# A change to a kernel

A Trainium2 kernel in Tile. Each change is traced through the code before it is run; then its result is given, and at the end why.

## The inputs

From the reference program:

~~~python
D_MODEL = 1024
BATCH = 1
SEQ = 512
DEPTH = 1
CHUNK = 128
RET_HEADS = 4
RET_DK = 128
RET_DV = 256
RET_QK_W = RET_HEADS * RET_DK
RET_V_W = RET_HEADS * RET_DV
SGU_GROUPS = 4
SGU_W = 1024
SGU_GW = SGU_W // SGU_GROUPS
D_FF = 2816
CONV_W = 3
ROPE_BASE = 10000.0
EPS = 1e-6
IN_SPLITS = (RET_QK_W, RET_QK_W, RET_V_W, RET_V_W, SGU_W, SGU_W, D_MODEL, D_MODEL)
IN_W = sum(IN_SPLITS)
kernel_name = "hybrid_retention_sgu_convffn_block"
_drawn_inputs = setup_inputs
def setup_inputs(seed: int = 0) -> dict:
    key = jax.random.key(seed)
    ks = jax.random.split(key, 20)
    f32 = jnp.float32
    nrm = lambda k, shape, s: jax.random.normal(k, shape, f32) * s
    gamma0 = 1.0 - 2.0 ** (-5.0 - np.arange(RET_HEADS, dtype=np.float32))
    logit0 = jnp.asarray(np.log(gamma0) - np.log1p(-gamma0), f32)
    return {
        "x": nrm(ks[0], (BATCH, SEQ, D_MODEL), 1.0),
        "g_pre_mix": 1.0 + nrm(ks[1], (D_MODEL,), 0.05),
        "w_in": nrm(ks[2], (D_MODEL, IN_W), D_MODEL ** -0.5),
        "ret_decay_logit": logit0[None, :] + nrm(ks[3], (2, RET_HEADS), 0.1),
        "sgu_ln_g": 1.0 + nrm(ks[4], (SGU_W,), 0.05),
        "sgu_ln_b": nrm(ks[5], (SGU_W,), 0.02),
        "w_spatial": nrm(ks[6], (SGU_GROUPS, CHUNK, CHUNK), CHUNK ** -0.5),
        "b_spatial": nrm(ks[7], (SGU_GROUPS, CHUNK), 0.02),
        "w_ret_o": nrm(ks[8], (RET_V_W, D_MODEL), RET_V_W ** -0.5),
        "w_sgu_o": nrm(ks[9], (SGU_W, D_MODEL), SGU_W ** -0.5),
        "w_out": nrm(ks[10], (D_MODEL, D_MODEL), D_MODEL ** -0.5),
        "g_post_mix": 1.0 + nrm(ks[11], (D_MODEL,), 0.05),
        "g_pre_ffn": 1.0 + nrm(ks[12], (D_MODEL,), 0.05),
        "w_up": nrm(ks[13], (D_MODEL, 2 * D_FF), D_MODEL ** -0.5),
        "conv_w": nrm(ks[14], (CONV_W, 2 * D_FF), CONV_W ** -0.5),
        "conv_b": nrm(ks[15], (2 * D_FF,), 0.02),
        "w_down": nrm(ks[16], (D_FF, D_MODEL), D_FF ** -0.5),
        "g_post_ffn": 1.0 + nrm(ks[17], (D_MODEL,), 0.05),
    }
def setup_inputs(seed=0):
    import zlib
    import numpy as np
    out = dict(_drawn_inputs(seed))
    spreads = {}
    factors = {'sgu_ln_b': 4.193, 'b_spatial': 4.633, 'conv_b': 3.396}
    for name, (base, spread) in spreads.items():
        noise = np.random.default_rng([zlib.crc32(name.encode()), seed]).standard_normal(out[name].shape)
        drawn = base * np.exp(spread * noise) if base else spread * noise
        out[name] = __import__('jax').numpy.asarray(drawn.astype(out[name].dtype))
    for name, factor in factors.items():
        out[name] = (out[name] * factor).astype(out[name].dtype)
    return out
~~~

## The kernel

This version passes the check below. Parts that the changes do not touch are left out, as marked.

~~~python
from contextlib import ExitStack
import numpy as np
import concourse.bass as bass
import concourse.tile as tile
from concourse import mybir
from concourse.masks import make_identity
from concourse._compat import with_exitstack
F32 = mybir.dt.float32
F32R = mybir.dt.float32r
AF = mybir.ActivationFunctionType
ALU = mybir.AluOpType
P = 128
D = 1024
S = 512
NT = S // P
KD = D // P
DFF = 2816
NF = DFF // P
H = 4
DK = 128
DV = 256
EPS = 1e-6
NW = 146
U0, GATE0, GATE1 = 32, 40, 72
LOOK = 4
NBLK = 76
WARM = 18
RES_OUT = 6
DOWN0 = NW - NF
DP = 9
WHOLE = NF - 2 * DP
EAGER = 7
PRE, FFNG, LNG, LNB = 0, 8, 16, 24
CW, CB = 32, 32 + 3 * 2 * NF
NPAR = CB + 2 * NF
@with_exitstack
def tile_block(ctx: ExitStack, tc, xT, x, wall, par, cs, decay, wsp, bsp, gpost, gffn, out):
    nc = tc.nc
    sb = ctx.enter_context(tc.tile_pool(name="sb", bufs=1))
    pp = ctx.enter_context(tc.tile_pool(name="pp", bufs=8, space=bass.MemoryType.PSUM))
    dp_ = ctx.enter_context(tc.tile_pool(name="dp", bufs=1, space=bass.MemoryType.DRAM))
    uid = [0]
    def nm(s):
        uid[0] += 1
        return f"{s}_{uid[0]}"
    def blk(dt=F32, n="blk", shape=(P, S)):
        return sb.tile(list(shape), dt, tag="blk", bufs=NBLK, name=nm(n))
    def tmp(n="tmp", shape=(P, S)):
        return sb.tile(list(shape), F32, tag="tmp", bufs=6, name=nm(n))
    def halves(n):
        return [blk(n=n), blk(n=n)]
    def small(n, w, bufs=2):
        return sb.tile([P, w], F32, tag=n, bufs=bufs, name=nm(n))
    def ps(shape=(P, S)):
        return pp.tile(list(shape), F32, tag="ps", name=nm("ps"))
    def const(n, shape):
        return sb.tile(list(shape), F32, tag=n, bufs=1, name=n)
    def copy(o, i):
        nc.scalar.activation(out=o, in_=i, func=AF.Copy)
    def as32(t):
        return t.bitcast(F32)
    def split(hi, lo, src):
        copy(hi, src)
        nc.vector.tensor_sub(lo, src, as32(hi))
    RES1 = NW - 22 - 44
    RES0 = RES1 - RES_OUT
    units = []
    i = 0
    while i < NW:
        pair = [(f, i) for f in ("B11", "B21", "T1", "T2", "T3", "T4", "B22")]
        if U0 <= i < GATE0:
            units += pair
            i += 2
        elif GATE0 <= i < GATE1:
            units += pair[:4] + [("blk", i + 2)] + pair[4:] + [("blk", i + 3)]
            i += 4
        elif i == DOWN0:
            for _ in range(2):
                pairs = [[("q", i + j), ("t", i + j)] for j in range(DP)]
                whole = [[("blk", i + DP)], [("blk", i + DP + 1)]]
                for u in pairs[:4] + whole[:1] + pairs[4:6] + whole[1:] + pairs[6:] if i == DOWN0 else pairs + whole:
                    units += u
                i += DP + WHOLE // 2
        else:
            units.append(("blk", i))
            i += 1
    w_ready, w_pos, w_held, w_raw = {}, [0, 0], [0], {}
    def raw_tile():
        return sb.tile([P, 1024], F32, tag="raw", bufs=4, name=nm("raw"))
    def slot(n, at=0, w=1024):
        return sb.tile([P, 1088], F32R, tag="w4", bufs=9, name=nm(n))[:, at : at + w]
    def w_block(i):
        raw = raw_tile() if i else raw0
        resident = RES0 <= i < RES1
        if i > 0:
            nc.sync.dma_start(raw, wall[i])
        if resident:
            hi, lo = [], []
            for c in range(2):
                h_, l_ = blk(F32R, "wh"), blk(F32R, "wl")
                split(h_, l_, raw[:, c * S : (c + 1) * S])
                hi.append(h_)
                lo.append(l_)
        else:
            at = 48 if i >= DOWN0 else 0
            hi, lo = slot("wh", at), slot("wl", at)
            if i == 0:
                pieces = [slice(0, P), slice(P, S), slice(S, 2 * S)]
                for f in pieces:
                    if f.start:
                        nc.sync.dma_start(raw[:, f], wall[i, :, f])
                    (nc.vector.tensor_copy if f.start == 0 else copy)(hi[:, f], raw[:, f])
                for f in pieces:
                    nc.vector.tensor_sub(lo[:, f], raw[:, f], as32(hi[:, f]))
            else:
                split(hi, lo, raw)
        return hi, lo
    def w_form(form, i):
        if form == "B11":
            a, b = raw_tile(), raw_tile()
            nc.sync.dma_start(a, wall[i])
            nc.sync.dma_start(b, wall[i + 1])
            w_raw["B11"], w_raw["B12"] = a[:, :S], a[:, S:]
            w_raw["B22"], w_raw["B21"] = b[:, :S], b[:, S:]
        elif form == "T1":
            t = raw_tile()
            w_raw["T1"], w_raw["T2"], w_raw["T3"], w_raw["T4"] = t[:, :S], t[:, S:], w_raw["B12"], t[:, S:]
            nc.vector.tensor_add(w_raw["T1"], w_raw["B11"], w_raw["B12"])
            nc.vector.tensor_add(w_raw["T3"], w_raw["B12"], w_raw["B22"])
            nc.gpsimd.tensor_tensor(out=w_raw["T2"], in0=w_raw["T1"], in1=w_raw["B22"], op=ALU.add)
        elif form == "T4":
            nc.gpsimd.tensor_tensor(out=w_raw["T4"], in0=w_raw["T2"], in1=w_raw["B21"], op=ALU.add)
        w = slot("wf", 16)
        split(w[:, :S], w[:, S:], w_raw[form])
        return w[:, :S], w[:, S:]
    def w_down(form, i):
        if form == "q":
            raw = w_raw["q"] = raw_tile()
            nc.sync.dma_start(raw, wall[i])
            raw = raw[:, : 3 * 256]
        else:
            b, raw = w_raw["q"], raw_tile()
            two = "p (n c) -> p n c"
            nc.vector.tensor_tensor(
                out=raw[:, :512].rearrange(two, n=2), in0=b[:, :512].rearrange(two, n=2),
                in1=b[:, None, 768:].to_broadcast([P, 2, 256]), op=ALU.add,
            )
            nc.vector.tensor_add(raw[:, 512:768], raw[:, :256], b[:, 256:512])
            nc.vector.tensor_add(raw[:, 768:], raw[:, 512:768], b[:, 512:768])
        w = 768 if form == "q" else 1024
        hi, lo = slot("dh", 48, w), slot("dl", 48, w)
        split(hi, lo, raw)
        return hi, lo
    def w_unit(u):
        return w_block(u[1]) if u[0] == "blk" else w_down(*u) if u[0] in "qt" else w_form(*u)
    def w_size(u):
        return 2 if u[0] in ("blk", "q", "t") else 1
    def w_get(look=LOOK):
        i = w_pos[0]
        w_pos[0] += 1
        room = 2 * look + (2 if w_size(units[i]) == 2 else 0)
        n = sum(w_size(u) for u in units[i : w_pos[1]])
        while w_pos[1] < len(units) and (w_pos[1] <= i or n + w_size(units[w_pos[1]]) <= max(room, 9 if look == LOOK else 0)):
            u = units[w_pos[1]]
            w_ready[w_pos[1]] = w_unit(u)
            w_pos[1] += 1
            n += w_size(u)
        return w_ready.pop(i)
    def mm3(o, ah, al, bh, bl, start, stop):
        nc.tensor.matmul(o, ah, bh, start=start, stop=False)
        nc.tensor.matmul(o, ah, bl, start=False, stop=False)
        nc.tensor.matmul(o, al, bh, start=False, stop=stop)
    part = const("part", [P, NPAR])
    nc.scalar.dma_start(part, par)
    raw0 = raw_tile()
    nc.scalar.dma_start(raw0[:, 0:P], wall[0, :, 0:P])
    wact = const("wact", [P, 16])
    warm = blk(n="warm", shape=(P, P))
    nc.vector.memset(warm, 0.0)
    w16 = warm.bitcast(mybir.dt.bfloat16)
    copy(wact, warm[:, 0:16])
    def col(i):
        return part[:, i : i + 1]
    xh, xl, xg = [], [], {}
    def load_x(k):
        t = tmp("xT")
        nc.sync.dma_start(t, xT[k])
        h_, l_ = blk(F32R, "xh"), blk(F32R, "xl")
        nc.scalar.activation(out=h_, in_=t, func=AF.Copy, scale=col(PRE + k))
        xh.append(h_)
        xl.append(l_)
        return t
    def x_low(k, t):
        nc.vector.scalar_tensor_tensor(
            out=xl[k], in0=t, scalar=col(PRE + k), in1=as32(xh[k]), op0=ALU.mult, op1=ALU.subtract
        )
    def x_scaled(k, t):
        xg[k] = blk(n="xg")
        nc.scalar.activation(out=xg[k], in_=t, func=AF.Copy, scale=col(PRE + k))
    hold = raw_tile()
    nc.vector.memset(hold[:, 0:16], 0.0)
    qk = [ps() for _ in range(8)]
    for _ in range(WARM):
        nc.tensor.matmul(qk[7][:, 0 : 2 * P], w16[:, 0:P], w16, start=True, stop=True)
    xts = []
    for k in range(KD):
        xt = load_x(k)
        xts.append(xt)
        if k:
            x_low(k, xt)
        if k == 2:
            copy(hold[:, 0:16], as32(xl[1])[:, 0:16])
        wh, wl = w_get(1 if k < 4 else LOOK)
        if k == 0:
            x_low(k, xt)
            for a, b in ((wh, xh), (wl, xh), (wh, xl)):
                for m in range(8):
                    nc.tensor.matmul(
                        qk[m], a[:, m * P : (m + 1) * P], b[0], start=a is wh and b is xh, stop=False
                    )
            continue
        if k > 1 and (k - 2) % 4 < 2:
            x_scaled(k - 2, xts[k - 2])
        for m in range(8):
            c = slice(m * P, (m + 1) * P)
            mm3(qk[m], wh[:, c], wl[:, c], xh[k], xl[k], False, k == KD - 1)
    T0, T1 = slice(0, 256), slice(256, 512)
    forms = {n: [] for n in ("S1", "S2", "S3", "S4")}
    def x_forms(k):
        a, b = xg[k], xg[k + 4]
        s_ = blk(n="xs")
        nc.vector.tensor_sub(s_[:, T0], a[:, T1], b[:, T1])
        nc.vector.tensor_sub(s_[:, T1], s_[:, T0], a[:, T0])
        nc.vector.tensor_sub(a[:, T0], a[:, T0], a[:, T1])
        nc.vector.tensor_add(a[:, T1], b[:, T0], s_[:, T1])
        for names, s_ in (("S1", "S2"), s_), (("S3", "S4"), a):
            h_, l_ = blk(F32R, "sh"), blk(F32R, "sl")
            split(h_, l_, s_)
            for n, t in zip(names, (T0, T1)):
                forms[n].append((h_[:, t], l_[:, t]))
    ident = const("ident", [P, P])
    make_identity(nc, ident)
    ones = const("ones", [P, P])
    nc.gpsimd.memset(ones, 1.0)
    wst = blk(n="wst")
    nhalf = const("nhalf", [P, 16])
    nc.gpsimd.memset(nhalf, -0.5)
    def rsqrt(o, v, scale, w):
        t = small("rs", 16, 4)
        nc.gpsimd.tensor_scalar(
            out=t[:, :w], in0=v, scalar1=scale, scalar2=EPS, op0=ALU.mult, op1=ALU.add
        )
        nc.gpsimd.tensor_tensor(out=o, in0=t[:, :w], in1=nhalf[:, :w], op=ALU.pow)
    ss = const("ss", [P, 16])
    for t in range(NT):
        for n in range(2):
            xt = blk(n="x0")
            nc.sync.dma_start(xt, x[t, :, n * S : (n + 1) * S])
            nc.scalar.activation(
                out=xt, in_=xt, func=AF.Square, accum_out=ss[:, 4 * n + t : 4 * n + t + 1]
            )
    nc.vector.tensor_add(ss[:, :NT], ss[:, :NT], ss[:, NT : 2 * NT])
    rstd = const("rstd", [P, NT])
    rsqrt(rstd, ss[:, :NT], 1.0 / D, NT)
    for k in range(2):
        x_forms(k)
    lgt = const("lgt", [P, 8])
    nc.gpsimd.dma_start(lgt, decay.rearrange("a h -> (a h)")[None, :].to_broadcast([P, 8]))
    la, lb, lc, lg = (const(n, [P, 8]) for n in ("la", "lb", "lc", "lg"))
    v = nc.vector
    v.tensor_scalar(out=la, in0=lgt, scalar1=-1.0, scalar2=None, op0=ALU.mult)
    v.tensor_tensor(out=la, in0=la, in1=lgt, op=ALU.min)
    nc.scalar.activation(out=la, in_=la, func=AF.Exp)
# ... lines 274 to 288 left out
    raw = []
# ... lines 290 to 305 left out
    rbc = blk(n="rbc")
# ... lines 307 to 312 left out
    v.tensor_mul(sinr, sinr, rbc)
    def iota(o, pattern, base, mult):
        nc.gpsimd.iota(
            o, pattern=pattern, base=base, channel_multiplier=mult,
            allow_small_or_imprecise_dtypes=True,
        )
    (dp, dn), (xp, xn) = halves("dd"), halves("xx")
    def clip(o, i, op):
        v.tensor_scalar(out=o, in0=i, scalar1=0.0, scalar2=None, op0=op)
# ... lines 322 to 337 left out
    def powers(o, p, n, h):
        v.tensor_scalar(out=o, in0=p, scalar1=lg[:, h : h + 1], scalar2=None, op0=ALU.mult)
        v.scalar_tensor_tensor(
            out=o, in0=n, scalar=lg[:, 4 + h : 5 + h], in1=o, op0=ALU.mult, op1=ALU.add
        )
        nc.scalar.activation(out=o, in_=o, func=AF.Exp)
        return o
    def rotary(m):
        a, b = blk(n="rot"), tmp("rb")
        v.tensor_mul(a, raw[m], cosr)
        v.tensor_mul(b[0:64], raw[m][64:128], sinr[64:128])
        v.tensor_mul(b[64:128], raw[m][0:64], sinr[0:64])
        v.tensor_add(a, a, b)
        return a
    def parts(src, n):
        h_, l_ = blk(F32R, n), blk(F32R, n)
        split(h_, l_, src)
        return h_, l_
    hd = {}
    def prep(h):
        k = rotary(4 + h)
        kp = parts(k, "k")
        q = rotary(h)
        qp = parts(q, "q")
        xi = powers(tmp("xi"), xp, xn, h)
        v.tensor_mul(q, q, xi)
        hd[h] = [qp, kp, parts(q, "qx"), k]
    def k_rows(h):
        k = hd[h][3]
        p = ps()
        for t in range(NT):
            nc.tensor.transpose(p[:, t * P : (t + 1) * P], k[:, t * P : (t + 1) * P], ident)
        kt = tmp("kt")
        v.tensor_mul(
            kt.rearrange("p (t d) -> p t d", t=NT),
            p.rearrange("p (t d) -> p t d", t=NT),
            zt[:, h, :, None].to_broadcast([P, NT, P]),
        )
        hd[h][3] = parts(kt, "kz")
# ... lines 377 to 390 left out
    def v_evac(acc, nh):
        for t in range(NT):
            h_, l_ = blk(F32R, "vh"), blk(F32R, "vl")
            nc.scalar.activation(out=h_, in_=acc[t], func=AF.Copy, scale=rstd[:, t : t + 1])
            v.scalar_tensor_tensor(
                out=l_, in0=acc[t], scalar=rstd[:, t : t + 1], in1=as32(h_),
                op0=ALU.mult, op1=ALU.subtract,
            )
            vh[t, nh], vl[t, nh] = h_, l_
# ... lines 400 to 422 left out
    def states(h):
        nh, e = h // 2, slice((h % 2) * DV, (h % 2 + 1) * DV)
        kh, kl = hd[h][3]
        s = ps()
        for d in range(2):
            for i in range(2):
                t = 2 * d + i
                c = slice(t * P, (t + 1) * P)
                mm3(s[:, d * DV : (d + 1) * DV], kh[:, c], kl[:, c], vh[t, nh][:, e], vl[t, nh][:, e],
                    i == 0, i == 1)
        return parts(s, "st")
# ... lines 434 to 469 left out
    def sv_evac(acc, nh):
        for t in range(NT):
            z = blk(n="sv")
            nc.scalar.activation(
                out=z, in_=acc[t], func=AF.Gelu_apprx_tanh, scale=rstd[:, t : t + 1]
            )
            v.bn_stats(out=sst[:, t, nh, :], in_=z)
            svz[t, nh] = z
        if nh == 1:
            for t in range(NT):
                v.bn_aggr(out=smv[:, t, :], in_=sst[:, t].rearrange("p a b -> p (a b)"))
            rsqrt(srstd, smv[:, :, 1], 1.0, NT)
    def sv_norm():
        for t in range(NT):
            for q in range(2):
                z = svz[t, q]
                v.tensor_scalar(
                    out=z, in0=z, scalar1=smv[:, t, 0:1], scalar2=srstd[:, t : t + 1],
                    op0=ALU.subtract, op1=ALU.mult,
                )
    ogh, ogl = [], []
    def transposed(src, hi, lo):
        for f in range(4):
            p = ps()
            for t in range(NT):
                nc.tensor.transpose(p[:, t * P : (t + 1) * P], src[t][:, f * P : (f + 1) * P], ident)
            h_, l_ = blk(F32R, "gh"), blk(F32R, "gl")
            split(h_, l_, p)
            hi.append(h_)
            lo.append(l_)
    def g_evac(acc, nh):
        for t in range(NT):
            g = tmp("g")
            nc.scalar.activation(out=g, in_=acc[t], func=AF.Silu, scale=rstd[:, t : t + 1])
            v.tensor_mul(o_sb[t, nh], o_sb[t, nh], g)
        transposed([o_sb[t, nh] for t in range(NT)], ogh, ogl)
    for h in range(H):
# ... lines 507 to 515 left out
        for _ in gen:
            pass
        (v_evac, sv_evac, sv_evac, g_evac)[h](acc, (1, 0, 1, 0)[h])
    for n, acc in enumerate(t_group()):
        if n < 2:
            for k in (n + 2, n + 6):
                t = tmp("xT")
                nc.gpsimd.dma_start(t, xT[k])
                x_scaled(k, t)
            x_forms(n + 2)
    sv_norm()
    g_evac(acc, 1)
    def f_block(ah, al, n, between=None):
        wh, wl = w_get()
        o = ps()
        for k in range(n):
            if between and k == n // 2:
                between()
            c = slice(k * P, (k + 1) * P)
            mm3(o, wh[:, c], wl[:, c], ah[k], al[k], k == 0, k == n - 1)
        return o
    class Pair:
        def __init__(self, func, alloc):
            self.func, self.t = func, [alloc(), alloc()]
            self.b = [ps() for _ in range(3)]
        def product(self, b, act, first, w=None):
            wh, wl = w or w_get()
            o = self.b[b][:, T0]
            for k in range(4):
                c = slice(k * P, (k + 1) * P)
                h_, l_ = act(k)
                for n, (w_, a_) in enumerate(((wh, h_), (wh, l_), (wl, h_))):
                    nc.tensor.matmul(
                        o, w_[:, c], a_, start=first and k == n == 0, stop=k == 3 and n == 2,
                        skip_group_check=True,
                    )
            return o
        @staticmethod
        def x(first, t):
            return lambda k: (xh[first + k][:, t], xl[first + k][:, t])
        @staticmethod
        def s(n):
            return lambda k: forms[n][k]
        def part1(self):
            c0, c1 = self.t
            o = self.product(0, self.x(0, T0), True)
            copy(c0[:, T0], o)
            o = self.product(1, self.x(4, T0), True)
            v.tensor_add(c0[:, T0], o, c0[:, T0])
            self.product(2, self.s("S1"), True)
            o = self.product(0, self.s("S2"), False)
            copy(c1[:, T0], o)
            v.tensor_mul(c0[:, T0], c0[:, T0], rbc[:, T0])
        def part2(self):
            c0, c1 = self.t
            o = self.product(0, self.s("S3"), False)
            copy(c1[:, T1], o)
            v.tensor_sub(c1[:, T1], self.b[2][:, T0], c1[:, T1])
            self.w = w_get(), w_get()
        def part3(self):
            c0, c1 = self.t
            o = self.product(0, self.x(4, T1), False, self.w[0])
            v.tensor_mul(c0[:, T1], o, rbc[:, T1])
            nc.scalar.activation(out=c0, in_=c0, func=self.func)
            o = self.product(2, self.s("S4"), False, self.w[1])
            v.tensor_sub(c1[:, T0], o, c1[:, T0])
            v.tensor_mul(c1, c1, rbc)
            nc.scalar.activation(out=c1, in_=c1, func=self.func)
    nc.sync.dma_start(wst, wsp)
    bst = blk(n="bst")
    nc.gpsimd.dma_start(bst, bsp.rearrange("g p -> (g p)")[None, :].to_broadcast([P, S]))
    rw = ps()
    nc.tensor.matmul(rw, ones, wst, start=True, stop=True)
    rws = blk(n="rws")
    copy(rws, rw)
    uT, late = [], None
    for j in range(KD // 2):
        p = Pair(AF.Gelu_apprx_tanh, lambda: blk(n="u"))
        p.part1()
        if late:
            late.part3()
        p.part2()
        late = p
        uT += p.t
    yh, yl = [], []
    def mix(j):
        gs = slice((j // 2) * P, (j // 2 + 1) * P)
        add = tmp("add", (P, P))
        v.scalar_tensor_tensor(
            out=add, in0=rws[:, gs], scalar=col(LNB + j), in1=bst[:, gs],
            op0=ALU.mult, op1=ALU.add,
        )
        o = ps()
        for t in range(NT):
# ... lines 610 to 615 left out
            )
        m = tmp("mix")
        v.scalar_tensor_tensor(
            out=m.rearrange("p (t q) -> p t q", t=NT),
            in0=o.rearrange("p (t q) -> p t q", t=NT),
            scalar=col(LNG + j),
            in1=add[:, None, :].to_broadcast([P, NT, P]),
            op0=ALU.mult,
            op1=ALU.add,
        )
        v.tensor_mul(uT[j], m, uT[j])
        h_, l_ = blk(F32R, "yh"), blk(F32R, "yl")
        split(h_, l_, uT[j])
        yh.append(h_)
        yl.append(l_)
    def gated_pair(ah, al, late=None):
        p = Pair(AF.Sigmoid, lambda: tmp("sig"))
        p.part1()
        if late:
            late.part3()
        o = [f_block(ah, al, KD)]
        p.part2()
        o.append(f_block(ah, al, KD, p.part3))
        return zip(o, p.t)
    r = []
    for j in range(KD // 2):
        for o, t in gated_pair(ogh, ogl, late if j == 0 else None):
            b = blk(n="r")
            v.tensor_mul(b, o, t)
            r.append(b)
        mix(2 * j)
        mix(2 * j + 1)
    mh, ml = [], []
    for j in range(KD // 2):
        for i, (o, t) in enumerate(gated_pair(yh, yl)):
            v.tensor_mul(t, o, t)
            nc.gpsimd.tensor_tensor(out=t, in0=t, in1=r[2 * j + i], op=ALU.add)
            h_, l_ = blk(F32R, "mh"), blk(F32R, "ml")
            split(h_, l_, t)
            mh.append(h_)
            ml.append(l_)
    def bcast(src, n):
        t = halves(n)
        for i in range(2):
            nc.gpsimd.dma_start(t[i], src[None, i * S : (i + 1) * S].to_broadcast([P, S]))
        return t
    class Down:
        def __init__(self, ah, al, nk, res):
            self.a, self.nk, self.res = (ah, al), nk, res
            self.acc = [[ps(), ps()] for _ in range(NT)]
            for k in range(nk - res):
                wh, wl = w_get()
                for t in range(NT):
                    for n in range(2):
                        f = slice(n * S, (n + 1) * S)
                        self.mms(t, k, n, wh[:, f], wl[:, f])
            self.held = [w_get() for _ in range(res)]
        def mms(self, t, k, n, bh, bl):
            c = slice(t * P, (t + 1) * P)
            ah, al = self.a[0][k][:, c], self.a[1][k][:, c]
            o = self.acc[t][n]
            nc.tensor.matmul(o, ah, bh, start=k == 0, stop=False)
            nc.tensor.matmul(o, ah, bl, start=False, stop=False)
            nc.tensor.matmul(o, al, bh, start=False, stop=k == self.nk - 1)
        def finish(self, t, n):
            for i, (wh, wl) in enumerate(self.held):
                self.mms(t, self.nk - self.res + i, n, wh[n], wl[n])
            return self.acc[t][n]
    def mean_square(q, i, p):
        j = tmp("junk")
        nc.scalar.activation(out=j, in_=p, func=AF.Square, scale=D ** -0.5, accum_out=q[:, i : i + 1])
    def row_scale(q):
        s_, o = small("qs", 1, 4), small("qr", 1, 4)
        v.scalar_tensor_tensor(
            out=s_, in0=q[:, 0:1], scalar=EPS, in1=q[:, 1:2], op0=ALU.add, op1=ALU.add
        )
        nc.gpsimd.tensor_tensor(out=o, in0=s_, in1=nhalf[:, 0:1], op=ALU.pow)
        return o
    gpm = bcast(gpost, "gpm")
    h2h, h2l = [], []
    x1 = [[dp_.tile([P, S], F32, tag=f"x1_{t}{n}", name=f"x1_{t}{n}") for n in range(2)] for t in range(NT)]
    for k in range(KD):
        h2h.append(blk(F32R, "h2h"))
        h2l.append(blk(F32R, "h2l"))
    def norms(t, acc):
        xt = halves("x1")
        for n in range(2):
            nc.sync.dma_start(xt[n], x[t, :, n * S : (n + 1) * S])
        q = small("q", 2, 4)
        for n in range(2):
            mean_square(q, n, acc[n])
        sc = row_scale(q)
        q = small("q", 2, 4)
        for n in range(2):
            z = tmp("z")
            v.scalar_tensor_tensor(
                out=z, in0=acc[n], scalar=sc, in1=gpm[n], op0=ALU.mult, op1=ALU.mult
            )
            v.tensor_add(xt[n], xt[n], z)
            mean_square(q, n, xt[n])
            nc.gpsimd.dma_start(x1[t][n], xt[n])
        sc = row_scale(q)
        zs = []
        for n in range(2):
            z = tmp("xn")
            v.tensor_scalar(
                out=z, in0=xt[n], scalar1=sc, scalar2=None, op0=ALU.mult
            )
            zs.append(z)
        return zs
    def turn(t, zs):
        c = slice(t * P, (t + 1) * P)
        for n in range(2):
            p = ps()
            for f in range(4):
                nc.tensor.transpose(p[:, f * P : (f + 1) * P], zs[n][:, f * P : (f + 1) * P], ident)
            for f in range(4):
                k = 4 * n + f
                pf = p[:, f * P : (f + 1) * P]
                nc.scalar.activation(
                    out=h2h[k][:, c], in_=pf, func=AF.Copy, scale=col(FFNG + k)
                )
                v.scalar_tensor_tensor(
                    out=h2l[k][:, c], in0=pf, scalar=col(FFNG + k), in1=as32(h2h[k][:, c]),
                    op0=ALU.mult, op1=ALU.subtract,
                )
    EARLY = 4
    early_w, early_o = [], []
    def early(e, q):
        if q == 0:
            early_w.append(w_get(1))
            early_o.append(ps())
        wh, wl = early_w[e]
        f = slice(q * 256, (q + 1) * 256)
        for k in range(KD):
            c = slice(k * P, (k + 1) * P)
            mm3(early_o[e][:, f], wh[:, c], wl[:, c], h2h[k][:, f], h2l[k][:, f], k == 0, k == KD - 1)
    dn_ = Down(mh, ml, KD, RES_OUT)
    zs = {}
    for t in range(NT):
        acc = [dn_.finish(t, 0)]
        if t > 1:
            turn(t - 2, zs[t - 2])
        acc.append(dn_.finish(t, 1))
        zs[t] = norms(t, acc)
    early(0, 0)
    turn(2, zs[2])
    for e in range(1, EARLY):
        early(e, 0)
    turn(3, zs[3])
    for e in range(EARLY):
        early(e, 1)
    gp, dforms = [], []
    def conv(o, m):
        c = tmp("cv")
        nc.scalar.activation(
            out=c, in_=o, func=AF.Identity, scale=col(CW + 3 * m + 1), bias=col(CB + m)
        )
        v.scalar_tensor_tensor(
            out=c[:, 1:S], in0=o[:, 0 : S - 1], scalar=col(CW + 3 * m), in1=c[:, 1:S],
            op0=ALU.mult, op1=ALU.add,
        )
        v.scalar_tensor_tensor(
            out=c[:, 0 : S - 1], in0=o[:, 1:S], scalar=col(CW + 3 * m + 2), in1=c[:, 0 : S - 1],
            op0=ALU.mult, op1=ALU.add,
        )
        return c
    def gated(ca, cb):
        nc.scalar.activation(out=ca, in_=ca, func=AF.Gelu_apprx_tanh)
        gp.append(blk(n="gp"))
        v.tensor_mul(gp[-1], ca, cb)
    def two_parts(t):
        h_, l_ = blk(F32R, "fh"), blk(F32R, "fl")
        split(h_, l_, t)
        return h_, l_
    def down_forms(j):
        a, b = gp[2 * j], gp[2 * j + 1]
        first = blk(F32R, "fa")
        split(first[:, T0], first[:, T1], a[:, T0])
        s_ = blk(n="fs")
        v.tensor_sub(s_[:, T0], a[:, T1], b[:, T1])
        v.tensor_sub(s_[:, T1], s_[:, T0], a[:, T0])
        v.tensor_sub(a[:, T0], a[:, T0], a[:, T1])
        v.tensor_add(a[:, T1], b[:, T0], s_[:, T1])
        bh, bl = two_parts(b)
        sh, sl = two_parts(s_)
        th, tl = two_parts(a)
        dforms.append({
            "A11": (first[:, T0], first[:, T1]), "A12": (bh[:, T0], bl[:, T0]), "A22": (bh[:, T1], bl[:, T1]),
            "S1": (sh[:, T0], sl[:, T0]), "S2": (sh[:, T1], sl[:, T1]),
            "S3": (th[:, T0], tl[:, T0]), "S4": (th[:, T1], tl[:, T1]),
        })
    for i in range(NF):
        cc = []
        for s_ in range(2):
            e = 2 * i + s_
            o = early_o[e] if e < EARLY else f_block(h2h, h2l, KD)
            cc.append(conv(o, e))
        gated(*cc)
        if i % 2 and i // 2 < EAGER:
            down_forms(i // 2)
    UNITS = (("q", 0, "A11"), ("q", 2, "A12"), ("q", 1, "S4"), ("t", 0, "S1"), ("t", 2, "S2"), ("t", 1, "S3"), ("t", 3, "A22"))
    M1, M2, M3, M5, M6, M7, M4, M8 = range(8)
    whole = []
    def products(m, j, steps={}):
        for n, (unit, at, act) in enumerate(UNITS):
            if n in (0, 3):
                wh, wl = w_get()
            if j == 0:
                m[n] = ps()
            f = slice(at * 256, (at + 1) * 256)
            ah, al = dforms[j][act]
            for t in range(2):
                c = slice(t * P, (t + 1) * P)
                o = m[n][:, t * 256 : (t + 1) * 256]
                for i, (a_, w_) in enumerate(((ah, wh), (ah, wl), (al, wh))):
                    nc.tensor.matmul(
                        o, a_[:, c], w_[:, f], start=j == t == i == 0,
                        stop=j == DP - 1 and i == 2 and n not in (M2, M3, M4), skip_group_check=True,
                    )
            steps.get(n, lambda: None)()
    def add_whole(m, t, g, w, last=False):
        wh, wl = w
        c = slice(t * P, (t + 1) * P)
        for n, b in enumerate(((M2, M3), (M4, M8))[t // 2]):
            o = m[b][:, (t % 2) * 256 : (t % 2 + 1) * 256]
            for k in range(2):
                f = slice(k * S + n * 256, k * S + (n + 1) * 256)
                ah, al = whole[2 * g + k]
                for i, (a_, w_) in enumerate(((ah, wh), (ah, wl), (al, wh))):
                    nc.tensor.matmul(
                        o, a_[:, c], w_[:, f], start=b == M8 and t == 2 and g == k == i == 0,
                        stop=last and k == 1 and i == 2, skip_group_check=True,
                    )
    m = {}
    m[M8] = ps()
    late = list(range(EAGER, DP))
    c11, c12, c21, c22 = c4 = [blk(n="c") for _ in range(4)]
    e1, e3, uu, yy = tmp("e1"), tmp("e3"), tmp("uu"), tmp("yy")
    def after6():
        v.tensor_add(uu, m[M6], e1)
        v.tensor_sub(c12, m[M5], uu)
        v.tensor_add(c12, c12, e3)
    def after7():
        v.tensor_add(e1, m[M7], uu)
        v.tensor_sub(yy, m[M5], e1)
        v.tensor_add(c22, c22, yy)
# ... lines 863 to 884 left out
    def first_share(t):
        zg.append(blk(n="zg"))
        for i in range(2):
            src = c4[2 * (t // 2) + i][:, (t % 2) * 256 : (t % 2 + 1) * 256]
            j = tmp("junk")
            nc.scalar.activation(out=j[:, :256], in_=src, func=AF.Square, scale=D ** -0.5, accum_out=qn[t][:, 2 + i : 3 + i])
            v.tensor_mul(zg[t][:, i * 256 : (i + 1) * 256], src, gpf[0][:, i * 256 : (i + 1) * 256])
        v.tensor_add(qn[t][:, 0:1], qn[t][:, 2:3], qn[t][:, 3:4])
    m = {}
    e1, uu, xx, yy = tmp("e1"), tmp("uu"), tmp("xx"), tmp("yy")
    def after6():
        v.tensor_add(uu, m[M6], e1)
        v.tensor_sub(xx, m[M5], uu)
    def after7():
        v.tensor_add(uu, m[M7], uu)
        v.tensor_sub(yy, m[M5], uu)
    steps = {M1: lambda: copy(e1, m[M1]), M6: after6, M7: after7}
    for j in range(DP):
        products(m, j, steps if j == DP - 1 else {})
        if 1 < j < 2 + NT:
            first_share(j - 2)
    ww = [w_get(), w_get()]
    m[M8] = ps()
    for t in range(NT):
        xt = halves("x1")
        for n in range(2):
            nc.sync.dma_start(xt[n], x1[t][n])
        for g in range(2):
            add_whole(m, t, g, ww[g], g == 1)
        z, zs_ = tmp("z"), tmp("zs")
        for i, (b, e) in enumerate((((M2, e1), (M3, xx)), ((M4, uu), (M8, yy)))[t // 2]):
            f = slice((t % 2) * 256, (t % 2 + 1) * 256)
            v.tensor_add(z[:, i * 256 : (i + 1) * 256], m[b][:, f], e[:, f])
        mean_square(qn[t], 1, z)
        v.tensor_mul(zs_, z, gpf[1])
        sc = row_scale(qn[t])
        zt = (zg[t], zs_)
        for i, (a, b) in enumerate(((0, 512), (512, 768), (768, 1024)) if t == NT - 1 else ((0, 512), (512, 1024))):
            f = slice(a % S, a % S + b - a)
            o = zt[a // S][:, f]
            v.scalar_tensor_tensor(
                out=o, in0=o, scalar=sc, in1=xt[a // S][:, f], op0=ALU.mult, op1=ALU.add
            )
            (nc.sync, nc.scalar)[i % 2].dma_start(out[t, :, a:b], o)
def _parts(a, n, w):
    k = a.shape[0] // P
    return a.reshape(k, P, n, w).transpose(2, 1, 0, 3).reshape(n, P, k * w)
def _rows(a):
    return a.reshape(a.shape[0] // P, P, a.shape[1])
def _pairs(a):
    return a.reshape(4, 2, P, S).transpose(0, 2, 1, 3).reshape(4, P, 2 * S)
def _inter(a, b):
    return np.stack([a, b], 1).reshape(2 * a.shape[0], *a.shape[1:])
def _two(a):
    b = _parts(a, 8, P).reshape(4, 2, P, 2, S)
    return np.stack([
        np.concatenate([b[:, 0, :, 0], b[:, 1, :, 0]], -1), np.concatenate([b[:, 1, :, 1], b[:, 0, :, 1]], -1),
    ], 1)
def _gates(a, w):
    return np.concatenate([_two(a), _parts(w, 8, P).reshape(4, 2, P, 1024)], 1).reshape(16, P, 1024)
def _quads(a):
    b = a.reshape(DP, 2, P, 2, 256)
    return np.concatenate([b[:, 0, :, 0], b[:, 1, :, 1], b[:, 1, :, 0], b[:, 0, :, 1]], -1)
def _down(a):
    r = 2 * DP * P
    return np.concatenate([
        p for n in range(2) for c in [a[:, n * S : (n + 1) * S]]
        for p in (_quads(c[:r]), c[r:].reshape(WHOLE // 2, 2, P, S).transpose(0, 2, 1, 3).reshape(-1, P, 1024))
    ])
def _cols(a):
    return np.ascontiguousarray(a.reshape(-1, P).T)
def _rope():
    half = DK // 2
    inv = (1.0 / (np.float32(10000.0) ** (np.arange(half, dtype=np.float32) / np.float32(half)))).astype(np.float32)
    ang = (np.arange(S, dtype=np.float32)[None, :] * inv[:, None]).astype(np.float32).astype(np.float64)
    c, s = np.cos(ang), np.sin(ang)
    return np.stack([np.concatenate([c, c]), np.concatenate([s, -s])]).astype(np.float32)
def kernel(**inputs):
    import concourse.bacc as bacc
    from concourse.bass_utils import run_bass_kernel_spmd
    i = {k: np.asarray(v_) for k, v_ in inputs.items()}
    x = i["x"][0]
    w = i["w_in"]
    q, k, vv, g, u, sv, ar, asg = np.split(w, [512, 1024, 2048, 3072, 4096, 5120, 6144], axis=1)
    up = i["w_up"]
    wall = np.concatenate([
        _rows(np.concatenate([q, k], 1)),
        _pairs(vv[:, :S]), _pairs(vv[:, S:]),
        _pairs(sv[:, :S]), _pairs(sv[:, S:]),
        _pairs(g[:, :S]), _pairs(g[:, S:]),
        _two(u).reshape(8, P, 1024),
        _gates(ar, i["w_ret_o"]),
        _gates(asg, i["w_sgu_o"]),
        _rows(i["w_out"]),
        _inter(_parts(up[:, :DFF], NF, P), _parts(up[:, DFF:], NF, P)),
        _down(i["w_down"]),
    ])
    assert wall.shape == (NW, P, 1024)
    cw = i["conv_w"].reshape(3, 2, NF, P).transpose(3, 2, 1, 0).reshape(P, -1)
    cb = i["conv_b"].reshape(2, NF, P).transpose(2, 1, 0).reshape(P, -1)
    par = np.concatenate([
        _cols(i["g_pre_mix"]), _cols(i["g_pre_ffn"]), _cols(i["sgu_ln_g"]), _cols(i["sgu_ln_b"]), cw, cb,
    ], 1)
    arrays = {
        "xT": x.T.reshape(KD, P, S),
        "x": x.reshape(NT, P, D),
        "wall": wall,
        "par": par,
        "cs": _rope(),
        "decay": i["ret_decay_logit"],
        "wsp": i["w_spatial"].transpose(2, 0, 1).reshape(P, S),
        "bsp": i["b_spatial"],
        "gpost": i["g_post_mix"],
        "gffn": i["g_post_ffn"],
    }
    arrays = {n: np.ascontiguousarray(a) for n, a in arrays.items()}
    nc = bacc.Bacc("TRN2", target_bir_lowering=False, num_devices=1, dynamic_dma_scratch_size=2048)
    args = [
        nc.dram_tensor(n, a.shape, mybir.dt.from_np(a.dtype), kind="ExternalInput").ap()
        for n, a in arrays.items()
    ]
    o = nc.dram_tensor("out", (NT, P, D), F32, kind="ExternalOutput").ap()
    with tile.TileContext(nc) as tc:
        tile_block(tc, *args, o)
    r = run_bass_kernel_spmd(nc, [arrays], core_ids=[0])
    return r.results[0]["out"].reshape(1, S, D)
~~~

## The check

Each version is built for the chip and then run in the instruction-level simulator with its race detector on. The run must end, and the outputs must be finite and agree with the reference within bounds. A version can fail by a data race, a semaphore race, a deadlock, NaN or inf, wrong values, a read of memory that it has not written, or a refusal by the build. The simulator fills memory that was never written with NaN and refuses most reads of bytes that still belong to an earlier tile. Tile gives a tile its slot at its first write; tiles of one tag take their slots in the order in which the code first writes them, while other ready work may be reordered; a deadlock over slots is found when the kernel is built.

## Change 1, to the kernel above

~~~diff
--- before.py
+++ after.py
@@ -30,6 +30,8 @@
 DP = 9
 WHOLE = NF - 2 * DP
 EAGER = 7
+UP0 = DOWN0 - 2 * NF
+COUPLES = [(i, i + 1) for i in range(3, 19, 2)]
 PRE, FFNG, LNG, LNB = 0, 8, 16, 24
 CW, CB = 32, 32 + 3 * 2 * NF
 NPAR = CB + 2 * NF
@@ -64,16 +66,22 @@
         nc.vector.tensor_sub(lo, src, as32(hi))
     RES1 = NW - 22 - 44
     RES0 = RES1 - RES_OUT
+    FORMS = ("B11", "B21", "T1", "T2", "T3", "T4", "B22")
     units = []
     i = 0
     while i < NW:
-        pair = [(f, i) for f in ("B11", "B21", "T1", "T2", "T3", "T4", "B22")]
+        pair = [(f, i) for f in FORMS]
         if U0 <= i < GATE0:
             units += pair
             i += 2
         elif GATE0 <= i < GATE1:
             units += pair[:4] + [("blk", i + 2)] + pair[4:] + [("blk", i + 3)]
             i += 4
+        elif i == UP0 + 2 * COUPLES[0][0]:
+            for a, b in COUPLES:
+                pair = [(f, UP0 + 2 * a) for f in FORMS]
+                units += pair[:4] + [("sum", UP0 + 2 * b)] + pair[4:] + [("sum", UP0 + 2 * b + 1)]
+            i = UP0 + 2 * COUPLES[-1][1] + 2
         elif i == DOWN0:
             for _ in range(2):
                 pairs = [[("q", i + j), ("t", i + j)] for j in range(DP)]
@@ -151,10 +159,20 @@
         hi, lo = slot("dh", 48, w), slot("dl", 48, w)
         split(hi, lo, raw)
         return hi, lo
+    def w_sum(i):
+        raw = raw_tile()
+        nc.sync.dma_start(raw, wall[i])
+        hi, lo = slot("wh"), slot("wl")
+        copy(hi, raw)
+        nc.scalar.activation(out=lo, in_=raw, func=AF.Copy, scale=-1.0)
+        nc.gpsimd.dma_start(lo, wall[i], accum_op=ALU.add)
+        return hi, lo
     def w_unit(u):
-        return w_block(u[1]) if u[0] == "blk" else w_down(*u) if u[0] in "qt" else w_form(*u)
+        if u[0] in ("blk", "sum"):
+            return (w_block if u[0] == "blk" else w_sum)(u[1])
+        return (w_down if u[0] in "qt" else w_form)(*u)
     def w_size(u):
-        return 2 if u[0] in ("blk", "q", "t") else 1
+        return 2 if u[0] in ("blk", "sum", "q", "t") else 1
     def w_get(look=LOOK):
         i = w_pos[0]
         w_pos[0] += 1
@@ -226,8 +244,8 @@
             mm3(qk[m], wh[:, c], wl[:, c], xh[k], xl[k], False, k == KD - 1)
     T0, T1 = slice(0, 256), slice(256, 512)
     forms = {n: [] for n in ("S1", "S2", "S3", "S4")}
-    def x_forms(k):
-        a, b = xg[k], xg[k + 4]
+    def x_forms(k, a=None, b=None, forms=forms):
+        a, b = a or xg[k], b or xg[k + 4]
         s_ = blk(n="xs")
         nc.vector.tensor_sub(s_[:, T0], a[:, T1], b[:, T1])
         nc.vector.tensor_sub(s_[:, T1], s_[:, T0], a[:, T0])
@@ -535,8 +553,9 @@
             mm3(o, wh[:, c], wl[:, c], ah[k], al[k], k == 0, k == n - 1)
         return o
     class Pair:
-        def __init__(self, func, alloc):
-            self.func, self.t = func, [alloc(), alloc()]
+        def __init__(self, func, alloc, a=None, scale=None):
+            self.func, self.t, self.scale = func, [alloc(), alloc()], scale
+            self.h, self.l, self.forms = a or (xh, xl, forms)
             self.b = [ps() for _ in range(3)]
         def product(self, b, act, first, w=None):
             wh, wl = w or w_get()
@@ -550,12 +569,10 @@
                         skip_group_check=True,
                     )
             return o
-        @staticmethod
-        def x(first, t):
-            return lambda k: (xh[first + k][:, t], xl[first + k][:, t])
-        @staticmethod
-        def s(n):
-            return lambda k: forms[n][k]
+        def x(self, first, t):
+            return lambda k: (self.h[first + k][:, t], self.l[first + k][:, t])
+        def s(self, n):
+            return lambda k: self.forms[n][k]
         def part1(self):
             c0, c1 = self.t
             o = self.product(0, self.x(0, T0), True)
@@ -565,7 +582,8 @@
             self.product(2, self.s("S1"), True)
             o = self.product(0, self.s("S2"), False)
             copy(c1[:, T0], o)
-            v.tensor_mul(c0[:, T0], c0[:, T0], rbc[:, T0])
+            if self.scale is not None:
+                v.tensor_mul(c0[:, T0], c0[:, T0], self.scale[:, T0])
         def part2(self):
             c0, c1 = self.t
             o = self.product(0, self.s("S3"), False)
@@ -575,12 +593,16 @@
         def part3(self):
             c0, c1 = self.t
             o = self.product(0, self.x(4, T1), False, self.w[0])
-            v.tensor_mul(c0[:, T1], o, rbc[:, T1])
-            nc.scalar.activation(out=c0, in_=c0, func=self.func)
+            if self.scale is None:
+                copy(c0[:, T1], o)
+            else:
+                v.tensor_mul(c0[:, T1], o, self.scale[:, T1])
+                nc.scalar.activation(out=c0, in_=c0, func=self.func)
             o = self.product(2, self.s("S4"), False, self.w[1])
             v.tensor_sub(c1[:, T0], o, c1[:, T0])
-            v.tensor_mul(c1, c1, rbc)
-            nc.scalar.activation(out=c1, in_=c1, func=self.func)
+            if self.scale is not None:
+                v.tensor_mul(c1, c1, self.scale)
+                nc.scalar.activation(out=c1, in_=c1, func=self.func)
     nc.sync.dma_start(wst, wsp)
     bst = blk(n="bst")
     nc.gpsimd.dma_start(bst, bsp.rearrange("g p -> (g p)")[None, :].to_broadcast([P, S]))
@@ -590,7 +612,7 @@
     copy(rws, rw)
     uT, late = [], None
     for j in range(KD // 2):
-        p = Pair(AF.Gelu_apprx_tanh, lambda: blk(n="u"))
+        p = Pair(AF.Gelu_apprx_tanh, lambda: blk(n="u"), None, rbc)
         p.part1()
         if late:
             late.part3()
@@ -629,7 +651,7 @@
         yh.append(h_)
         yl.append(l_)
     def gated_pair(ah, al, late=None):
-        p = Pair(AF.Sigmoid, lambda: tmp("sig"))
+        p = Pair(AF.Sigmoid, lambda: tmp("sig"), None, rbc)
         p.part1()
         if late:
             late.part3()
@@ -692,11 +714,13 @@
         nc.gpsimd.tensor_tensor(out=o, in0=s_, in1=nhalf[:, 0:1], op=ALU.pow)
         return o
     gpm = bcast(gpost, "gpm")
-    h2h, h2l = [], []
+    h2h, h2l, h2 = [], [], []
+    h2forms = {n: [] for n in ("S1", "S2", "S3", "S4")}
     x1 = [[dp_.tile([P, S], F32, tag=f"x1_{t}{n}", name=f"x1_{t}{n}") for n in range(2)] for t in range(NT)]
     for k in range(KD):
         h2h.append(blk(F32R, "h2h"))
         h2l.append(blk(F32R, "h2l"))
+        h2.append(blk(n="h2"))
     def norms(t, acc):
         xt = halves("x1")
         for n in range(2):
@@ -731,14 +755,12 @@
                 nc.tensor.transpose(p[:, f * P : (f + 1) * P], zs[n][:, f * P : (f + 1) * P], ident)
             for f in range(4):
                 k = 4 * n + f
-                pf = p[:, f * P : (f + 1) * P]
                 nc.scalar.activation(
-                    out=h2h[k][:, c], in_=pf, func=AF.Copy, scale=col(FFNG + k)
+                    out=h2[k][:, c], in_=p[:, f * P : (f + 1) * P], func=AF.Copy, scale=col(FFNG + k)
                 )
-                v.scalar_tensor_tensor(
-                    out=h2l[k][:, c], in0=pf, scalar=col(FFNG + k), in1=as32(h2h[k][:, c]),
-                    op0=ALU.mult, op1=ALU.subtract,
-                )
+                if t % 2:
+                    d = slice((t - 1) * P, (t + 1) * P)
+                    split(h2h[k][:, d], h2l[k][:, d], h2[k][:, d])
     EARLY = 4
     early_w, early_o = [], []
     def early(e, q):
@@ -805,15 +827,33 @@
             "S1": (sh[:, T0], sl[:, T0]), "S2": (sh[:, T1], sl[:, T1]),
             "S3": (th[:, T0], tl[:, T0]), "S4": (th[:, T1], tl[:, T1]),
         })
-    for i in range(NF):
-        cc = []
-        for s_ in range(2):
-            e = 2 * i + s_
-            o = early_o[e] if e < EARLY else f_block(h2h, h2l, KD)
-            cc.append(conv(o, e))
-        gated(*cc)
-        if i % 2 and i // 2 < EAGER:
-            down_forms(i // 2)
+    def tile_done(i, o):
+        gated(*(conv(t, 2 * i + s_) for s_, t in enumerate(o)))
+        if i < COUPLES[-1][1]:
+            if i % 4 == 3:
+                down_forms(len(dforms))
+        elif len(dforms) < EAGER:
+            down_forms(len(dforms))
+    for k in range(4):
+        x_forms(k, h2[k], h2[k + 4], h2forms)
+    couples = dict(COUPLES)
+    i = 0
+    while i < NF:
+        if i in couples:
+            p = Pair(None, lambda: tmp("c"), (h2h, h2l, h2forms))
+            p.part1()
+            o = [f_block(h2h, h2l, KD)]
+            p.part2()
+            o.append(f_block(h2h, h2l, KD, p.part3))
+            tile_done(i, p.t)
+            tile_done(i + 1, o)
+            i += 2
+        else:
+            o = []
+            for e in (2 * i, 2 * i + 1):
+                o.append(early_o[e] if e < EARLY else f_block(h2h, h2l, KD))
+            tile_done(i, o)
+            i += 1
     UNITS = (("q", 0, "A11"), ("q", 2, "A12"), ("q", 1, "S4"), ("t", 0, "S1"), ("t", 2, "S2"), ("t", 1, "S3"), ("t", 3, "A22"))
     M1, M2, M3, M5, M6, M7, M4, M8 = range(8)
     whole = []
@@ -940,6 +980,13 @@
     return np.stack([
         np.concatenate([b[:, 0, :, 0], b[:, 1, :, 0]], -1), np.concatenate([b[:, 1, :, 1], b[:, 0, :, 1]], -1),
     ], 1)
+def _up(a):
+    for i, _ in COUPLES:
+        b, c = a[2 * i].reshape(P, 2, S), a[2 * i + 1].reshape(P, 2, S)
+        a[2 * i : 2 * i + 2] = np.stack([
+            np.concatenate([b[:, 0], c[:, 0]], -1), np.concatenate([c[:, 1], b[:, 1]], -1),
+        ])
+    return a
 def _gates(a, w):
     return np.concatenate([_two(a), _parts(w, 8, P).reshape(4, 2, P, 1024)], 1).reshape(16, P, 1024)
 def _quads(a):
@@ -976,7 +1023,7 @@
         _gates(ar, i["w_ret_o"]),
         _gates(asg, i["w_sgu_o"]),
         _rows(i["w_out"]),
-        _inter(_parts(up[:, :DFF], NF, P), _parts(up[:, DFF:], NF, P)),
+        _up(_inter(_parts(up[:, :DFF], NF, P), _parts(up[:, DFF:], NF, P))),
         _down(i["w_down"]),
     ])
     assert wall.shape == (NW, P, 1024)
~~~

### Trace

1. The hunks, in order.
- Constants: `UP0 = 124 - 44 = 80`; `COUPLES` = (3,4), (5,6) … (17,18).
- `FORMS` and `units`: from block 86, each couple gives seven form units and two "sum" units.
- `w_sum`: new; one "raw" tile, two "w4" slots (F32R), two ScalarE copies, one accumulating GpSimd DMA.
- `w_unit`, `w_size`: route "sum", size 2.
- `x_forms`: takes operands and a forms dict.
- `Pair`: takes activations and an optional scale.
- The two existing `Pair` calls pass `rbc`.
- `h2`: eight more "blk" tiles; `h2forms`.
- `turn`: writes `h2[k]`, splits on odd `t`.
- FFN loop: couples use `Pair` with "tmp" tiles and three "ps" banks; new `down_forms` schedule.
- Host `_up`: rearranges blocks 2i and 2i+1.

2. Unit list against consumption. The branch fires at `i = 80 + 6 = 86` and leaves `i = 80 + 36 + 2 = 118`. Blocks 80 to 85 (tiles 0 to 2) and 118 to 123 (tiles 19 to 21) stay "blk". For couple (3,4) the units are B11, B21, T1, T2 at 86, sum 88, T3, T4, B22, sum 89. The loop takes four in `part1`, one in `f_block`, T3 by `product` plus T4 and B22 in `part2`, and one in the second `f_block`. Couple (17,18) uses 114, 115, 116, 117. Nine made, nine taken, in the order of the gate section.

3. `_up` against `_two`. `_two` builds [first block half 0, second block half 0] and [second block half 1, first block half 1]. `_up` builds `[b[:,0], c[:,0]]` and `[c[:,1], b[:,1]]`, the same layout; `np.stack` makes a copy before the assignment. So `c0` is block 2i (`up[:, :DFF]`) and `c1` is block 2i+1, and `conv(t, 2*i + s_)` picks matching columns. The layout holds.

4. `Pair` with `scale=None`. `c0[:, T0]` is written in `part1`, `c0[:, T1]` by `copy` in `part3`, `c1[:, T0]` in `part1` and `part3`, and `c1[:, T1]` in `part2`. Both tiles are whole before `conv` reads them. `func=None` is used only under the scale branches. The older callers get `rbc` and `(xh, xl, forms)`, so their instructions are unchanged.

5. `turn` and `h2`. `turn(0)` writes columns 0:128, and `turn(1)` writes 128:256 and then splits `d = 0:256`. `early(0, 0)` reads 0:256 after that. `turn(2)` and `turn(3)` fill 256:512 before `early(e, 1)`. `x_forms` overwrites `h2[k]` in place only after the splits have read it, a tile dependency that Tile orders. `a or xg[k]` tests the truth of a tile object, which the Trainium skill does not cover.

6. `down_forms` schedule. Calls come at i = 3, 7, 11, 15 (j = 0 to 3), then i = 18, 19, 20 (j = 4, 5, 6); at 21 the length is 7 = `EAGER`. j = 6 needs `gp[13]`, present at i = 20. Seven forms exist at the end, as `late = range(EAGER, DP)` expects.

7. Are "ps" and "tmp" slots enough? At i = 3 the four `early_o` banks have been read. A couple holds three banks plus two `f_block` banks, 5 of 8, and the next couple's three make 8. For "tmp" (6): `c0`, `c1`, two "cv" tiles for tile i and two for tile i+1 make 6. The next `c0` needs a slot that `gated` or `conv` frees, and neither depends on it. No cycle shows here.

8. Are "blk" slots enough (76)? During the loop `h2h` and `h2l` hold 16 and `h2forms` holds 4 × 4 = 16. At i = 18 four forms hold 4 × 7 = 28 and `gp[8..18]` holds 11, giving 71; `ident` and the like have their own tags, and `gpm` is finished after `norms`. At i = 15, three forms (21), `gp[6..15]` (10), 32 and eight new tiles also give 71. After couple (17,18) the 16 `h2forms` tiles are released. Five slots remain for tiles that the left-out lines may keep, so a deadlock is not shown.

9. `w_sum`, legality. `nc.gpsimd.dma_start(lo, wall[i], accum_op=ALU.add)` has an F32 source in DRAM and an F32R destination in SBUF. The Trainium skill, "DMA: Bandwidth & Descriptors", puts accumulate and cast on the GpSimd queue only, and says that a float32r destination always casts. The queue is the right one for both; whether both may be combined in one transfer the page does not say. `dynamic_dma_scratch_size=2048` already carries [128, 512] GpSimd DMAs; a [128, 1024] transfer has the same 128 rows. A refusal stays possible but does not follow from the lines.

10. `w_sum`, ordering. The same page warns that an accumulating DMA reads its destination and writes it later, and that a write landing in between is lost. The activation writes all of `lo` first, and the DMA then writes the same tile, so Tile places a wait between them. The matmuls read `lo` after the DMA's completion. `wall[i]` is only read. No unordered pair appears.

11. `w_sum`, values. Does `lo` end as the remainder of the weight? The line is `activation(out=lo, in_=raw, func=AF.Copy, scale=-1.0)`, with input `raw` and output F32R. `split` relies on a ScalarE copy into F32R rounding: `copy(hi, src)` then `tensor_sub(lo, src, as32(hi))` would give zero otherwise. The same write path gives `lo = round(-raw)`, which for a sign-symmetric rounding equals `-hi`. So reading `raw` in place of `hi` changes nothing.

12. The accumulate then forms `-hi + w`. Two readings exist.
- The add takes the F32 source as it stands: `lo = w - hi`, stored exactly or rounded to F32R, which is the quantity `split` produces.
- The cast rounds the source before the add: `lo = round(w) - hi`, zero or nearly so. The term `mm3(... al, bh ...)` then vanishes for 16 of the 44 up blocks, and those weights carry only F32R precision.

The Trainium skill does not say where the cast falls relative to the add, nor how many bits F32R keeps. Under the first reading the values hold. Under the second the error is one rounding step per weight, and the bounds of the check are not printed.

13. Pair numerics for the FFN. The forms S1 to S4 are built from `h2`, already scaled by `col(FFNG + k)`, with `a = h2[k]` and `b = h2[k + 4]`, as for `xg`. The activations are normalised in `norms`, so no `rbc` is needed. Each form is split into hi and lo, and errors grow only by small factors.

14. "raw" (4) and "w4" (9) pressure. A couple uses raw tiles a, b, t and one per sum, the counts of a gate group with its two "blk" units, and `w_size` is 2 for both. The tenth slot is never requested while nine are unread, since `w_get` caps look-ahead at `max(room, 9)` with `room` 8 or 10. In a couple, a cap of 10 applies only when the current unit has size 2, and its matmuls wait on no later unit, so its slots free.

15. Weighing. Indices, layout, first writes and slot counts close on printed lines. No fault is certain. The riskiest new access is the accumulating DMA onto `lo`; its order is closed by the activation that writes the whole of `lo` beforehand, and its value by step 11 under the first reading of step 12. Remaining risks, in the order met: a refusal of cast with accumulate on F32R at build, a "blk" deadlock from the five-slot margin, then a lost low part. The forecast is a pass, with modest confidence.

Verdict before the run: it passes the check (chance of passing: 52 in 100).

### Result

The version passed the check. It also gave the right result on a Trainium2 chip.

## Why change 1 passed

A near version deadlocked:

~~~text
DeadlockException: Deadlock detected!
Tile fa_1151_6675 (needed by I-6676, InstActivation from kernel.py::61) is waiting for a slot of tag 'blk' of pool 'sb' (bufs=76); all of that tag's slots are held by fa_1003_5747, fa_1040_5979, fa_1077_6211, fa_1114_6443, fa_912_5193, fa_966_5515, fh_1005_5755, fh_1007_5759, fh_1009_5763, fh_1042_5987, fh_1044_5991, fh_1046_5995, fh_1079_6219, fh_1081_6223, fh_1083_6227, fh_1116_6451, fh_1118_6455, fh_1120_6459, fh_914_5201, fh_916_5205, fh_918_5209, fh_968_5523, fh_970_5527, fh_972_5531, fl_1006_5756, fl_1008_5760, fl_1010_5764, fl_1043_5988, fl_1045_5992, fl_1047_5996, fl_1080_6220, fl_1082 [cut]
[cut]
~~~

From that version to this one:

~~~diff
--- before.py
+++ after.py
@@ -32,5 +32,5 @@
 EAGER = 7
 UP0 = DOWN0 - 2 * NF
-COUPLES = [(i, i + 1) for i in range(3, 21, 2)]
+COUPLES = [(i, i + 1) for i in range(3, 19, 2)]
 PRE, FFNG, LNG, LNB = 0, 8, 16, 24
 CW, CB = 32, 32 + 3 * 2 * NF
@@ -166,5 +166,5 @@
         copy(hi, raw)
         nc.scalar.activation(out=lo, in_=raw, func=AF.Copy, scale=-1.0)
-        nc.gpsimd.dma_start(as32(lo), wall[i], accum_op=ALU.add)
+        nc.gpsimd.dma_start(lo, wall[i], accum_op=ALU.add)
         return hi, lo
     def w_unit(u):
@@ -830,6 +830,9 @@
     def tile_done(i, o):
         gated(*(conv(t, 2 * i + s_) for s_, t in enumerate(o)))
-        if i % 2 and i // 2 < EAGER:
-            down_forms(i // 2)
+        if i < COUPLES[-1][1]:
+            if i % 4 == 3:
+                down_forms(len(dforms))
+        elif len(dforms) < EAGER:
+            down_forms(len(dforms))
     for k in range(4):
         x_forms(k, h2[k], h2[k + 4], h2forms)
~~~

The resource that the near version ran out of is the "blk" tag, with 76 slots. The change adds 16 `h2forms` tiles that stay live until the last couple's products, beside the 16 of `h2h` and `h2l`. Each `down_forms` call leaves seven tiles that are read only after the FFN loop.

The near version kept `if i % 2 and i // 2 < EAGER`. At i = 13, six forms hold 42, `h2h`, `h2l` and `h2forms` hold 32, and `gp[12]` and `gp[13]` hold 2, which makes 76. The message agrees: six "fa" tiles hold slots and a seventh, `fa_1151_6675`, waits at the activation in `copy` (line 61), its first write, in `split(first[:, T0], first[:, T1], a[:, T0])`. The rule comes from the code and the message: a tile's first write needs a free slot of its tag, and every holder here is freed only by work behind that write. The original kernel has the same schedule but no `h2forms`, so it held 60 there.

`if i % 4 == 3` keeps this version right. Only four forms exist while `h2forms` is live, at most 63 + 8 = 71 slots at i = 15. The other three forms follow at i = 18, 19 and 20, after those 16 tiles are released. Counting releases inside `down_forms`, the peak in the FFN loop is 73, at i = 20.

The trace in hindsight. Step 8 decided it, though step 15 named the accumulating DMA as riskiest.

False steps:
- Step 8, "At i = 18 … giving 71": `h2forms` is last read before `gp[17]` is written, so 16 + 28 + 11 = 55.
- Steps 8 and 15, "Five slots remain": i = 20 starts at 42 + 9 + 16 = 67 and peaks at 73, leaving three.
- Step 14, "never requested while nine are unread": `room` is 10 for a size-2 unit, so a tenth is requested and waits.

The result settles that cast with accumulate builds and that values stay in bounds, on the chip too. Which reading of step 12 holds stays open. Steps 9 and 12 left their questions open; step 8 counted from printed lines and left open only what the left-out lines may keep.

To carry over. When a change adds long-lived tiles to a shared tag, count the tag's live tiles at every trip where another producer leaves tiles for later readers, including the trips after the new tiles are released, and compare the peak with `bufs`.
